# A change to a kernel

A Trainium2 kernel in Tile. Each change is traced through the code before it is run; then its result is given, and at the end why.

## The inputs

From the reference program:

~~~python
D_MODEL = 2048
BATCH = 1
SEQ = 512
DEPTH = 1
D_MIX = D_MODEL
NSA_WIDTH = D_MIX // 2
NSA_HEAD_DIM = 64
NSA_HEADS = NSA_WIDTH // NSA_HEAD_DIM
NSA_KV_HEADS = 4
NSA_GROUP = NSA_HEADS // NSA_KV_HEADS
NSA_KV_WIDTH = NSA_KV_HEADS * NSA_HEAD_DIM
CMP_BLOCK = 32
CMP_STRIDE = 16
CMP_HIDDEN = 4 * NSA_HEAD_DIM
SEL_BLOCK = 64
SEL_TOP = 8
SEL_BONUS = 1.0e4
WINDOW = 512
Q_BLOCK = 128
HGRN_WIDTH = D_MIX - NSA_WIDTH
HGRN_HEAD_DIM = 128
HGRN_HEADS = HGRN_WIDTH // HGRN_HEAD_DIM
HGRN_CHUNK = 64
EPS = 1e-6
NEG_INF = -1e30
IN_SPLITS = [NSA_WIDTH] + [NSA_KV_WIDTH] * 6 + [3 * NSA_HEADS, NSA_WIDTH] + [HGRN_WIDTH] * 4
D_IN = sum(IN_SPLITS)
kernel_name = "hymba_nsa_hgrn2_layer"
_drawn_inputs = setup_inputs
def setup_inputs(seed: int = 0) -> dict:
    key = jax.random.key(seed)
    ks = jax.random.split(key, 16)
    nrm = lambda k, shape, s: jax.random.normal(k, shape, dtype=jnp.float32) * s
    gain = lambda k, shape: 1.0 + nrm(k, shape, 0.02)
    return {
        "x": nrm(ks[0], (BATCH, SEQ, D_MODEL), 1.0),
        "norm_in": gain(ks[1], (DEPTH, D_MODEL)),
        "w_in": nrm(ks[2], (DEPTH, D_MODEL, D_IN), D_MODEL ** -0.5),
        "cmp_pe_k": nrm(ks[3], (DEPTH, CMP_BLOCK, NSA_HEAD_DIM), 0.1),
        "cmp_w1_k": nrm(ks[4], (DEPTH, CMP_BLOCK * NSA_HEAD_DIM, CMP_HIDDEN), (CMP_BLOCK * NSA_HEAD_DIM) ** -0.5),
        "cmp_w2_k": nrm(ks[5], (DEPTH, CMP_HIDDEN, NSA_HEAD_DIM), CMP_HIDDEN ** -0.5),
        "cmp_pe_v": nrm(ks[6], (DEPTH, CMP_BLOCK, NSA_HEAD_DIM), 0.1),
        "cmp_w1_v": nrm(ks[7], (DEPTH, CMP_BLOCK * NSA_HEAD_DIM, CMP_HIDDEN), (CMP_BLOCK * NSA_HEAD_DIM) ** -0.5),
        "cmp_w2_v": nrm(ks[8], (DEPTH, CMP_HIDDEN, NSA_HEAD_DIM), CMP_HIDDEN ** -0.5),
        "lower_bounds": nrm(ks[9], (DEPTH + 1, HGRN_WIDTH), 0.1),
        "nsa_out_norm": gain(ks[10], (DEPTH, NSA_WIDTH)),
        "hgrn_out_norm": gain(ks[11], (DEPTH, HGRN_WIDTH)),
        "w_out": nrm(ks[12], (DEPTH, D_MIX, D_MODEL), D_MIX ** -0.5),
        "final_norm": gain(ks[13], (D_MODEL,)),
    }
def setup_inputs(seed=0):
    import zlib
    import numpy as np
    out = dict(_drawn_inputs(seed))
    spreads = {}
    factors = {'norm_in': 2.769,
     'cmp_pe_k': 8.0,
     'nsa_out_norm': 32.608,
     'hgrn_out_norm': 31.459,
     'final_norm': 7.692,
     'cmp_pe_v': 4.57}
    for name, (base, spread) in spreads.items():
        noise = np.random.default_rng([zlib.crc32(name.encode()), seed]).standard_normal(out[name].shape)
        drawn = base * np.exp(spread * noise) if base else spread * noise
        out[name] = __import__('jax').numpy.asarray(drawn.astype(out[name].dtype))
    for name, factor in factors.items():
        out[name] = (out[name] * factor).astype(out[name].dtype)
    return out
~~~

## The kernel

This version passes the check below. Parts that the changes do not touch are left out, as marked.

~~~python
from contextlib import ExitStack
import numpy as np
import concourse.bass as bass
import concourse.tile as tile
from concourse import mybir
from concourse._compat import with_exitstack
from concourse.masks import make_identity
FP32 = mybir.dt.float32
F32R = mybir.dt.float32r
I32 = mybir.dt.int32
AF = mybir.ActivationFunctionType
ALU = mybir.AluOpType
AX = mybir.AxisListType
P = 128
S = 512
D = 2048
NT = S // P
NK = D // P
HEADS = 16
GROUPS = 4
DH = 64
HH = 8
EPS = 1e-6
BIG = 1e30
WCOLS = 1024
WBUF = 10
NSLAB = 38
PJ = 4
AHEAD = 2
FILL = (62, 62.5, 62, 41)
KWB = 4
EVA = "AD"
C_Q, C_KC, C_VC, C_KS, C_VS, C_KW, C_VW, C_GT, C_ZA = 0, 1024, 1280, 1536, 1792, 2048, 2304, 2560, 2608
C_QH, C_FH, C_IH, C_ZH = 3632, 4656, 5680, 6704
@with_exitstack
def hymba_layer(ctx: ExitStack, tc: tile.TileContext, x, norm_in, w_in, pe_k, w1_k, w2_k,
                pe_v, w1_v, w2_v, lower_bounds, nsa_norm, hgrn_norm, w_out, final_norm, out):
    nc = tc.nc
    x2 = x.rearrange("b t d -> (b t) d")
    out2 = out.rearrange("b t d -> (b t) d")
    w_in2 = w_in.rearrange("l d c -> (l d) c")
    w_out2 = w_out.rearrange("l d c -> (l d) c")
    const = ctx.enter_context(tc.tile_pool(name="const", bufs=1))
    big = ctx.enter_context(tc.tile_pool(name="big", bufs=1))
    slab = ctx.enter_context(tc.tile_pool(name="slab", bufs=NSLAB))
    small = ctx.enter_context(tc.tile_pool(name="small", bufs=2))
    psum = ctx.enter_context(tc.tile_pool(name="psum", bufs=1, space=bass.MemoryType.PSUM))
    cnt = [0, 0]
    def nm(s):
        cnt[0] += 1
        return f"{s}_{cnt[0]}"
    def sl(dt=FP32):
        return slab.tile([P, 512], dt, name=nm("s"), tag="s")
    def b8(tag, dt=FP32):
        return big.tile([P, 2048], dt, name=nm(tag), tag=tag, bufs=1)
    def b4(tag, bufs, dt=FP32):
        return big.tile([P, WCOLS], dt, name=nm(tag), tag=tag, bufs=bufs)
    def pj():
        return psum.tile([P, 512], FP32, name=nm("pj"), tag="pj", bufs=PJ)
    def ps_lp():
        return psum.tile([P, 512], FP32, name=nm("lp"), tag="lp", bufs=2)
    def ps_tp():
        return psum.tile([P, 512], FP32, name=nm("tp"), tag="tp", bufs=1)
    def ps_ot():
        return psum.tile([P, 512], FP32, name=nm("ot"), tag="ot", bufs=1)
    def sm(n, tag, dt=FP32, bufs=2):
        return small.tile([P, n], dt, name=nm(tag), tag=tag, bufs=bufs)
    def run(*gens):
        st = [[g, t, 0.0] for g, t in gens]
        while st:
            e = min(st, key=lambda e: e[2] / e[1])
            try:
                c = next(e[0])
                e[2] = max([o[2] / o[1] for o in st if o is not e]) * e[1] + 1e-6 if c is None else e[2] + c
            except StopIteration:
                st.remove(e)
    def chain(*gens):
        for g in gens:
            yield from g
    def upto(gen, cost):
        while cost > 0:
            c = next(gen, None)
            if c is None:
                return
            cost -= c
            yield c
    ident = const.tile([P, P], FP32, name="ident")
    make_identity(nc, ident)
    def rsqrt(ss, n, inv, tag, bufs=2):
        a = sm(n, tag + "a", bufs=bufs)
        nc.vector.tensor_scalar(a, ss, inv, EPS, ALU.mult, ALU.add)
        yi = sm(n, tag + "i", I32, bufs=bufs)
        nc.vector.tensor_scalar(yi, a.bitcast(I32), 1, None, ALU.logical_shift_right)
        nc.vector.tensor_scalar(yi, yi, -1, 0x5F3759DF, ALU.mult, ALU.add)
        y = yi.bitcast(FP32)
        t = sm(n, tag + "t", bufs=bufs)
        for _ in range(3):
            nc.vector.tensor_tensor(t, y, y, ALU.mult)
            nc.vector.tensor_tensor(t, t, a, ALU.mult)
            nc.vector.tensor_scalar(t, t, -0.5, 1.5, ALU.mult, ALU.add)
            nc.vector.tensor_tensor(y, y, t, ALU.mult)
        return y
    warm = const.tile([1, 1], FP32, name="warm")
    nc.vector.memset(warm, 0.0)
    nc.scalar.activation(warm, warm, AF.Exp)
    rows_g = const.tile([16, P], FP32, name="rows_g")
    nc.sync.dma_start(out=rows_g, in_=norm_in.rearrange("l (k d) -> (l k) d", d=P))
    def load_raw(src, k0, kt, c0, c, eng=None):
        raw = b4("w", WBUF)[:, 0:kt * c].rearrange("p (k c) -> p k c", k=kt)
        (eng or nc.sync).dma_start(out=raw, in_=src[k0 * P:(k0 + kt) * P, c0:c0 + c].rearrange("(k p) c -> p k c", p=P))
        return raw
    FIRST = ((0, 2), (2, 2), (4, 4), (8, 4), (12, 4))
    xt, first_w = [], []
# ... lines 114 to 124 left out
    rows = const.tile([64, P], FP32, name="rows")
    for r0, src in ((0, lower_bounds.rearrange("l (h d) -> (l h) d", d=P)),
                    (16, pe_k.rearrange("l (u i) d -> (l u) (i d)", i=2)),
                    (32, pe_v.rearrange("l (u i) d -> (l u) (i d)", i=2)),
                    (48, nsa_norm.rearrange("l (h d) -> (l h) d", d=P)),
                    (56, hgrn_norm.rearrange("l (h d) -> (l h) d", d=P))):
# ... lines 131 to 133 left out
    col = const.tile([P, 80], FP32, name="col")
# ... lines 135 to 140 left out
    def split(src_ps, g, hi, lo):
        nc.scalar.mul(hi, src_ps, g)
        nc.vector.scalar_tensor_tensor(lo, src_ps, g, hi.bitcast(FP32), ALU.mult, ALU.subtract)
    def x_turn(c):
        k0, kt = FIRST[c]
        for k in range(kt):
            kk = k0 + k
            tps = (ps_lp, ps_tp, pj, ps_lp, ps_ot, pj)[kk % 6]()
            for t in range(NT):
                nc.tensor.transpose(tps[:, t * P:(t + 1) * P], xt[c][t][:, k * P:(k + 1) * P], ident)
            split(tps, col[:, kk:kk + 1], hT[0][kk], hT[1][kk])
    ss_in = const.tile([P, NT, 5], FP32, name="ss_in")
    def x_squares(c):
        n = FIRST[c][1] * P
        for t in range(NT):
            junk = sl()
            nc.scalar.activation(junk[:, 0:n], xt[c][t], AF.Square, accum_out=ss_in[:, t, c:c + 1])
    rs = const.tile([P, 2, NT], FP32, name="rs")
    rs_bc = const.tile([P, 512], FP32, name="rs_bc")
    def x_norm():
        ss = sm(NT, "ss")
        nc.vector.tensor_reduce(ss, ss_in, AX.X, ALU.add)
        nc.vector.tensor_copy(rs[:, 0, :], rsqrt(ss, NT, 1.0 / D, "rx"))
        nc.vector.tensor_scalar(rs[:, 1, :], rs[:, 0, :], 0.5, None, ALU.mult)
        bp = ps_tp()
        for t in range(NT):
            nc.tensor.transpose(bp[:, t * P:(t + 1) * P], rs[:, 0, t:t + 1].broadcast_to([P, P]), ident)
        nc.scalar.copy(rs_bc, bp)
    lbt = const.tile([P, 4, 8], FP32, name="lbt")
# ... lines 170 to 185 left out
    dist = const.tile([P, 512], FP32, name="dist")
    nc.gpsimd.iota(dist, pattern=[[-1, 512]], base=384, channel_multiplier=1,
                   allow_small_or_imprecise_dtypes=True)
    mbias = const.tile([P, 512], FP32, name="mbias")
# ... lines 190 to 192 left out
    distc = const.tile([P, NT, 32], FP32, name="distc")
    nc.gpsimd.iota(distc, pattern=[[P, NT], [-16, 32]], base=-31, channel_multiplier=1,
                   allow_small_or_imprecise_dtypes=True)
    maskc = const.tile([P, NT, 32], FP32, name="maskc")
# ... lines 197 to 199 left out
    keepc = const.tile([P, NT, 32], FP32, name="keepc")
# ... lines 201 to 204 left out
    hmask = const.tile([P, 8, 128], I32, name="hmask")
    for m in hmf:
        nc.gpsimd.memset(m, 1.0)
    def window(v, h, step, lo, width):
        nc.gpsimd.affine_select(out=v, in_=v, pattern=[[0, 2], [-step, P // step], [0, h]], compare_op=ALU.is_ge,
                                fill=0.0, base=-lo, channel_multiplier=1)
        nc.gpsimd.affine_select(out=v, in_=v, pattern=[[0, 2], [step, P // step], [0, h]], compare_op=ALU.is_ge,
                                fill=0.0, base=lo + width - 1, channel_multiplier=-1)
# ... lines 213 to 216 left out
    for i in range(2):
        nc.gpsimd.tensor_copy(hmask[:, 4 * i:4 * i + 4, :].rearrange("p a b -> p (a b)"), hmf[i])
    def load_w(src, k0, kt, c0, c, wt=None, raw=None):
        if raw is None:
            raw = load_raw(src, k0, kt, c0, c)
        if wt is None:
            wt = (b4("w", WBUF, F32R), b4("w", WBUF, F32R))
        hi, lo = [w[:, 0:kt * c].rearrange("p (k c) -> p k c", k=kt) for w in wt]
        nc.scalar.copy(hi, raw)
        nc.vector.tensor_tensor(lo, raw, hi.bitcast(FP32), ALU.subtract)
        return hi, lo
# ... lines 228 to 230 left out
        def prepare(c):
            w = load_w(w_in2, FIRST[c][0], FIRST[c][1], C_KC, 256, raw=first_w[c])
            x_turn(c)
            return w
# ... lines 235 to 249 left out
    def proj_fm(acc, c0, c):
# ... lines 251 to 254 left out
        for k0 in range(0, NK, kt):
            hi, lo = load_w(w_in2, k0, kt, c0, c)
            for j in range(n):
                for k in range(kt):
# ... lines 259 to 264 left out
                    if k % 4 == 3 or k == kt - 1:
                        yield mm * (k % 4 + 1)
    def proj_tm(acc, src, aT, c0, c, done=None):
        kt = WCOLS // c
        acc += [pj() for _ in range(NT)]
        mm = 0.215 * 3 * c / 512
        groups = [[(k0, min(kt, NK - k0))] for k0 in range(0, NK, kt)]
        if len(groups) > 2:
            groups[-2:] = [groups[-2] + groups[-1]]
        for gr in groups:
            end = sum(gr[-1])
            while end > len(aT[0]):
                yield None
            ws = [load_w(src, k0, n, c0, c) for k0, n in gr]
            for t in range(NT):
                o = acc[t][:, 0:c]
                for (k0, n), (hi, lo) in zip(gr, ws):
                    for k in range(n):
                        kk = k0 + k
                        ah, al = aT[0][kk][:, t * P:(t + 1) * P], aT[1][kk][:, t * P:(t + 1) * P]
                        nc.tensor.matmul(o, ah, hi[:, k, :], start=kk == 0, stop=False)
                        nc.tensor.matmul(o, al, hi[:, k, :], start=False, stop=False)
                        nc.tensor.matmul(o, ah, lo[:, k, :], start=False, stop=kk == NK - 1)
                if done is not None and end == NK:
                    done(t, acc[t])
                yield mm * (end - gr[0][0])
    kc_hi = const.tile([P, P], F32R, name="kc_hi")
    kc_lo = const.tile([P, P], F32R, name="kc_lo")
# ... lines 293 to 317 left out
    def compress(blk, w1, w2, is_k):
        w1h = []
        for u0 in range(0, 16, 4):
            w = b4("w", WBUF).rearrange("p (u c) -> p u c", u=4)
            nc.sync.dma_start(out=w, in_=w1[0, u0 * P:(u0 + 4) * P, :].rearrange("(u p) c -> p u c", p=P))
            w1h.append(w)
            if u0 == 0:
                w2t = sl()[:, 0:256].rearrange("p (f a d) -> p f a d", f=2, a=2)
                for a in range(2 if is_k else 1):
                    nc.sync.dma_start(out=w2t[:, :, a, :], in_=w2[0].rearrange("(f p) d -> p f d", p=P))
                h1p = [ps_lp(), ps_lp()]
            for u in range(u0, u0 + 4):
                for hf in range(2):
                    nc.tensor.matmul(h1p[hf][:, 0:P], w[:, u % 4, hf * P:(hf + 1) * P],
                                     blk[u // 4][:, (u % 4) * P:(u % 4 + 1) * P], start=u == 0, stop=u == 15)
            yield 1.7
        h1 = sl()
        a, b = h1[:, 0:256], h1[:, 256:512]
        for hf in range(2):
            nc.scalar.copy(a[:, hf * P:(hf + 1) * P], h1p[hf][:, 0:P])
        nc.vector.tensor_tensor(b, a, a, ALU.mult)
        nc.vector.tensor_scalar(b, b, 0.044715, 1.0, ALU.mult, ALU.add)
        nc.vector.tensor_tensor(b, b, a, ALU.mult)
        nc.scalar.activation(b, b, AF.Tanh, scale=float(np.sqrt(2.0 / np.pi)))
        nc.vector.scalar_tensor_tensor(b, b, 1.0, a, ALU.add, ALU.mult)
        yield 1.0
        cp = ps_tp()
        if is_k:
            for hf in range(2):
                nc.tensor.matmul(cp[:, 0:P], w2t[:, hf].rearrange("p a d -> p (a d)"), b[:, hf * P:(hf + 1) * P],
                                 start=hf == 0, stop=hf == 1)
            nc.scalar.mul(kc_hi, cp[:, 0:P], 0.5)
            nc.vector.scalar_tensor_tensor(kc_lo, cp[:, 0:P], 0.5, kc_hi.bitcast(FP32), ALU.mult, ALU.subtract)
        else:
            br = [sl(), sl()]
            for hf in range(2):
                nc.scalar.copy(br[hf].rearrange("p (g r n) -> p g r n", g=4, r=4),
                               b[:, hf * P:(hf + 1) * P].rearrange("p (g n) -> p g n", g=4).unsqueeze(2)
                               .broadcast_to([P, 4, 4, 32]))
            yield 0.5
            for g in range(4):
                for hf in range(2):
                    nc.tensor.matmul(cp[:, g * DH:(g + 1) * DH], br[hf][:, g * P:(g + 1) * P], w2t[:, hf, 0, :],
                                     start=hf == 0, stop=hf == 1)
            for r in range(4):
                pr = slice(r * 32, (r + 1) * 32)
                for i in range(2):
                    dst = vc_bd[i].rearrange("p (g c) -> p g c", g=2)[pr, :, r * DH:(r + 1) * DH]
                    src = cp[pr, i * P:(i + 1) * P].rearrange("p (g d) -> p g d", g=2)
                    if i:
                        nc.vector.tensor_scalar(dst, src, 0.5, None, ALU.mult)
                    else:
                        nc.scalar.mul(dst, src, 0.5)
        yield 0.5
    def split_dma(acc_ps, scale, dsts):
        f, hi, lo = sl(), sl(F32R), sl(F32R)
        nc.vector.scalar_tensor_tensor(f, acc_ps, scale, rs_bc, ALU.mult, ALU.mult)
        nc.scalar.copy(hi, f)
        nc.vector.tensor_tensor(lo, f, hi.bitcast(FP32), ALU.subtract)
        for dst, half_, part, half in dsts:
            src = (hi, lo)[part]
            nc.sync.dma_start(out=dst[half_ * 64:half_ * 64 + 64, :].bitcast(FP32),
                              in_=src[half * 64:half * 64 + 64, :].bitcast(FP32))
    kd = [[None, None] for _ in range(GROUPS)]
    q2 = [None] * HEADS
    def make_kd(g2, b):
        acc = []
        yield from proj_fm(acc, (C_KS, C_KW)[b] + g2 * P, P)
        if b == 0:
            t = [sl(F32R) for _ in range(4)]
            v = t
        else:
            t = [small.tile([P, 544], F32R, name=nm("kw"), tag="kw", bufs=KWB) for _ in range(4)]
            v = [a[:, 32:544] for a in t]
            for i in range(4):
                g = 2 * g2 + i // 2
                src = (kc_hi, kc_lo)[i % 2]
                nc.gpsimd.tensor_copy(t[i][:, 0:32], src[:, g * 32:(g + 1) * 32].bitcast(FP32))
        split_dma(acc[0], 1.0, [(v[0], 0, 0, 0), (v[0], 1, 0, 0), (v[1], 0, 1, 0), (v[1], 1, 1, 0),
                                (v[2], 0, 0, 1), (v[2], 1, 0, 1), (v[3], 0, 1, 1), (v[3], 1, 1, 1)])
        kd[2 * g2][b], kd[2 * g2 + 1][b] = t[0:2], t[2:4]
    def make_q(p):
        acc = []
        yield from proj_fm(acc, C_Q + p * P, P)
        qe, qo = sl(F32R), sl(F32R)
        split_dma(acc[0], -DH ** -0.5, [(qe, 0, 0, 0), (qe, 1, 1, 0), (qo, 0, 0, 1), (qo, 1, 1, 1)])
        q2[2 * p], q2[2 * p + 1] = qe, qo
    v_tok = [sl() for _ in range(NT)]
    gates = const.tile([P, NT, 48], FP32, name="gates")
    def vs_done(t, acc):
        nc.scalar.mul(v_tok[t][:, 0:256], acc[:, 0:256], rs[:, 0, t:t + 1])
    def vw_done(t, acc):
        nc.scalar.mul(v_tok[t][:, 256:512], acc[:, 0:256], rs[:, 0, t:t + 1])
        nc.scalar.activation(gates[:, t, :], acc[:, 256:304], AF.Tanh, scale=rs[:, 1, t:t + 1])
        nc.vector.tensor_scalar(gates[:, t, :], gates[:, t, :], 0.5, 0.5, ALU.mult, ALU.add)
    o_nsa = [None] * 8
    ycs = {}
    def slope(h):
        return float(np.float32(2.0 ** (-8.0 * (h + 1) / 16)))
    def head_setup(h):
        g, r = h // 4, h % 4
        if h % 2 == 0:
            o_nsa[h // 2] = sl()
        if r == 0:
            ycs[g] = sl()
        yv = ycs[g].rearrange("p (i r n) -> p i r n", i=4, r=4)[:, :, r, :]
        nc.gpsimd.tensor_scalar(yv, distc, slope(h), None, ALU.mult)
        nc.gpsimd.tensor_tensor(yv, yv, maskc, ALU.add)
        bias = sl()
        nc.vector.scalar_tensor_tensor(bias, dist, slope(h), mbias, ALU.mult, ALU.add)
        return {"h": h, "yv": yv, "bias": bias, "ls": sm(8, "ls", bufs=3), "pt": [[None] * 3 for _ in range(2)]}
    def scores(e, i, b):
        h, yv = e["h"], e["yv"]
        n = (i + 1) * P
        qs = q2[h][:, i * P:(i + 1) * P]
        kh, kl = kd[h // 4][b]
        lp = ps_lp()
        w = 32 if b == 1 and i < 3 else 0
        f = 0 if b == 0 or i < 3 else 32
        nc.tensor.matmul(lp[:, 0:n + w], qs, kh[:, f:f + n + w], start=True, stop=False)
        nc.tensor.matmul(lp[:, 0:n + w], qs, kl[:, f:f + n + w], start=False, stop=True)
        if b == 1 and i == 0:
            q3 = q2[h][:, 3 * P:4 * P]
            nc.tensor.matmul(lp[:, 160:192], q3, kh[:, 0:32], start=True, stop=False)
            nc.tensor.matmul(lp[:, 160:192], q3, kl[:, 0:32], start=False, stop=True)
        y = sl()
        mn = sm(1, "mn", bufs=6)
        nc.vector.tensor_tensor_reduce(out=y[:, 0:n], in0=e["bias"][:, 384 - i * P:512], in1=lp[:, w:w + n],
                                       scale=1.0, scalar=3e38, op0=ALU.add, op1=ALU.min, accum_out=mn)
        if b == 1 and i == 0:
            nc.vector.tensor_tensor(yv[:, 0:4:3, :], yv[:, 0:4:3, :],
                                    lp[:, 0:320].rearrange("p (a c) -> p a c", a=2)[:, :, 0:32], ALU.add)
        elif w:
            nc.vector.tensor_tensor(yv[:, i, :], yv[:, i, :], lp[:, 0:32], ALU.add)
        nc.scalar.activation(y[:, 0:n], y[:, 0:n], AF.Exp, bias=mn, scale=-1.0,
                             accum_out=e["ls"][:, 2 * i + b:2 * i + b + 1])
        return y
    def flip(e, i, b, y):
        n = (i + 1) * P
        pt = e["pt"]
        tps = pj()
        for j in range(i + 1):
            nc.tensor.transpose(tps[:, j * P:(j + 1) * P], y[:, j * P:(j + 1) * P], ident)
        if i % 2 == 0:
            for c in range(1 + i // 2):
                pt[b][i // 2 + c] = sl()
        pa_, pb_, pc_ = pt[b]
        if i == 0:
            parts = [(pa_[:, 0:P], tps[:, 0:P])]
        elif i == 1:
            parts = [(pa_[:, P:3 * P], tps[:, 0:2 * P])]
        else:
            q0 = (i - 2) * P
            parts = [(pb_.rearrange("p (j c) -> p j c", j=2)[:, :, q0:q0 + P],
                      tps[:, 0:2 * P].rearrange("p (j c) -> p j c", j=2)),
                     (pc_[:, q0:q0 + (i - 1) * P], tps[:, 2 * P:n])]
        for dst, src in parts:
            cnt[1] += 1
            if EVA[cnt[1] % len(EVA)] == "A":
                nc.scalar.copy(dst, src)
            else:
                nc.vector.tensor_copy(dst, src)
    def weigh(e, i):
        g = e["h"] // 4
        if i == 1:
            e["ot"] = ps_ot()
            steps = [(0, 0, 0, 2), (1, 0, 2, 1)]
        else:
            steps = [(0, 1, 0, 2), (1, 1, 2, 2), (2, 2, 0, 2), (3, 2, 2, 1)]
        for j, pi, o0, w in steps:
            q0 = (i + 1 - w) * P
            for b in range(2):
                nc.tensor.matmul(e["ot"][b * 64:(b + 1) * 64, q0:(i + 1) * P],
                                 v_tok[j][:, b * 256 + g * DH:b * 256 + (g + 1) * DH],
                                 e["pt"][b][pi][:, o0 * P:(o0 + w) * P], start=j == 0, stop=j == i,
                                 skip_group_check=True)
    def head_out(e):
        h, ls = e["h"], e["ls"]
        ots = sl()
        nc.scalar.copy(ots, e["ot"])
        nc.vector.reciprocal(ls, ls)
        lsv = ls.rearrange("p (i b) -> p i b", b=2)
        nc.vector.tensor_tensor(lsv, lsv, gates[:, :, 3 * h + 1:3 * h + 3], ALU.mult)
        yield 0.1
        otk = ps_tp()
        for i in range(NT):
            nc.tensor.transpose(otk[:, i * P:(i + 1) * P], ots[:, i * P:(i + 1) * P], ident)
        tmp = sl()
        nc.vector.tensor_tensor(tmp.rearrange("p (a d) -> p a d", d=DH), otk.rearrange("p (a d) -> p a d", d=DH),
                                ls.unsqueeze(2).broadcast_to([P, 8, DH]), ALU.mult)
        t4 = tmp.rearrange("p (i b d) -> p i b d", i=4, b=2)
        oc = o_nsa[h // 2].rearrange("p (i r d) -> p i r d", i=4, r=2)[:, :, h % 2, :]
        nc.gpsimd.tensor_tensor(oc, t4[:, :, 0, :], t4[:, :, 1, :], ALU.add)
        yield 0.5
    def attention():
        units = [(h, i, b) for h in range(HEADS) for i in range(NT) for b in range(2)]
        es, ys_, late = {}, {}, []
        def step(gen):
            return next(gen, None)
        for u in range(len(units) + AHEAD):
            if u < len(units):
                h, i, b = units[u]
                while q2[h] is None or kd[h // 4][b] is None:
                    yield None
                if h not in es:
                    es[h] = head_setup(h)
                ys_[u] = scores(es[h], i, b)
                yield (0.24, 0.24, 0.33, 0.44)[i]
            v = u - AHEAD
            if v >= 0:
                h, i, b = units[v]
                flip(es[h], i, b, ys_.pop(v))
                yield 0.11 * (i + 1)
                if late:
                    c = next(late[0], None)
                    if c is None:
                        late.pop(0)
                    else:
                        yield c
                if b == 1 and i % 2 == 1:
                    if i == 3:
                        weigh(es[h], 1)
                        weigh(es[h], 3)
                        yield 2.5
                        late.append(head_out(es.pop(h)))
                        if h % 4 == 3:
                            late.append(attn_cmp(h // 4))
        for g in late:
            yield from g
    def attn_cmp(g):
        yc = ycs[g]
        yv = yc.rearrange("p (i r n) -> p i r n", i=4, r=4)
        y3 = yc.rearrange("p (a n) -> p a n", n=32)
        mn = sm(16, "cmn")
        nc.vector.tensor_reduce(mn, y3, AX.X, ALU.min)
        nc.vector.tensor_tensor(y3, y3, mn.unsqueeze(2).broadcast_to([P, 16, 32]), ALU.subtract)
        nc.scalar.activation(yc, yc, AF.Exp, scale=-1.0)
        nc.vector.tensor_tensor(yv, yv, keepc.unsqueeze(2).broadcast_to([P, 4, 4, 32]), ALU.mult)
        lsum = sm(16, "cls")
        nc.vector.tensor_reduce(lsum, y3, AX.X, ALU.add)
        nc.vector.tensor_scalar(lsum, lsum, 1e-30, None, ALU.max)
        nc.vector.reciprocal(lsum, lsum)
        gc = gates[:, :, 12 * g:12 * g + 12].rearrange("p i (r b) -> p i r b", b=3)
        l4 = lsum.rearrange("p (i r) -> p i r", i=4)
        nc.vector.tensor_tensor(l4, l4, gc[:, :, :, 0], ALU.mult)
        nc.vector.tensor_tensor(y3, y3, lsum.unsqueeze(2).broadcast_to([P, 16, 32]), ALU.mult)
        yield 0.5
        tps = ps_tp()
        for i in range(NT):
            nc.tensor.transpose(tps[:, i * P:(i + 1) * P], yc[:, i * P:(i + 1) * P], ident)
        pct = sl()
        nc.scalar.copy(pct, tps)
        yield 0.5
        vb = vc_bd[g // 2][:, (g % 2) * 256:(g % 2 + 1) * 256]
        for i0 in range(0, NT, 2):
            ocp = ps_tp()
            for i in range(2):
                nc.tensor.matmul(ocp[:, i * 256:(i + 1) * 256], pct[:, (i0 + i) * P:(i0 + i + 1) * P], vb,
                                 start=True, stop=True)
            for pr in range(2):
                oc = o_nsa[2 * g + pr].rearrange("p (i c) -> p i c", i=4)[:, i0:i0 + 2, :]
                nc.vector.tensor_tensor(oc, oc, ocp.rearrange("p (i c) -> p i c", i=2)[:, :, pr * P:(pr + 1) * P],
                                        ALU.add)
            yield 0.9
    o_h = [None] * HH
    def hgrn_head(hh, x0, f, vt):
# ... lines 584 to 593 left out
        def tot():
            nb = 512 // lv["h"]
            return lv["t"][:, lv["off"]:lv["off"] + nb].rearrange("p (b two) -> p b two", two=2)
        def halves(a, h, side):
            return a.rearrange("p (b two h) -> p b two h", two=2, h=h)[:, :, side, :]
        def right2(a, jp, h):
            return a[:, jp * 256:(jp + 1) * 256].rearrange("p (j b two h) -> p j b two h",
                                                           j=2, two=2, h=h)[:, :, :, 1, :]
        def bc(col_, h):
            return col_.unsqueeze(2).broadcast_to([P, 256 // h, h])
        def up_q():
            h = lv["h"]
            v = halves(qp, h, 1)
            nc.vector.tensor_tensor(v, v, bc(tot()[:, :, 0], h), ALU.mult)
        def up_k():
            h = lv["h"]
            v = halves(k, h, 0)
            nc.vector.tensor_tensor(v, v, bc(tot()[:, :, 1], h), ALU.mult)
        def up_t():
            h = lv["h"]
            tv = tot()
            nb = 512 // h
            off = 0 if h == 1 else lv["off"] + nb
            nc.vector.tensor_tensor(tt[:, off:off + nb // 2], tv[:, :, 0], tv[:, :, 1], ALU.mult)
            lv.update(t=tt, off=off, h=2 * h)
# ... lines 619 to 639 left out
        for mi, h in ((1, 2), (4, 8)):
# ... lines 641 to 649 left out
            for jp in range(2):
                nc.scalar.copy(x[jp][:, :, 64:128].rearrange("p j (b h) -> p j b h", h=2 * h), right2(qp, jp, 2 * h))
                nc.vector.tensor_tensor(
                    x[jp][:, :, 128:192].rearrange("p j (b h) -> p j b h", h=2 * h), right2(qp, jp, 2 * h),
# ... lines 654 to 657 left out
            yield 1.3
        while lv["h"] < 32:
            up_q()
            up_k()
            up_t()
        lp = ps_tp()
        for j in range(NT):
            for s in range(2):
                b0 = j * P + s * 64
                nc.tensor.matmul(lp[s * 64:s * 64 + 32, j * 32:(j + 1) * 32], k[:, b0:b0 + 32], qp[:, b0 + 32:b0 + 64],
                                 start=True, stop=True)
        d5 = dg.rearrange("p (j a w) -> p j a w", j=4, w=32)
        for s in range(2):
            nc.scalar.copy(d5[s * 64:s * 64 + 32, :, 2 * s + 1, :],
                           lp[s * 64:s * 64 + 32, 0:P].rearrange("p (j w) -> p j w", j=4))
        up_q()
        up_k()
        up_t()
        lp = ps_tp()
        for j in range(NT):
            nc.tensor.matmul(lp[0:64, j * 64:(j + 1) * 64], k[:, j * P:j * P + 64], qp[:, j * P + 64:j * P + 128],
                             start=True, stop=True)
        nc.vector.tensor_copy(dg.rearrange("p (j t) -> p j t", j=4)[0:64, :, 64:128],
                              lp[0:64, 0:256].rearrange("p (j w) -> p j w", j=4))
        up_q()
        up_k()
        up_t()
        yield 1.2
        off = lv["off"]
        tps = ps_tp()
        for j in range(3):
            nc.tensor.transpose(tps[:, j * P:(j + 1) * P], k[:, j * P:(j + 1) * P], ident)
        kt = sl()
        nc.scalar.copy(kt[:, 0:384], tps[:, 0:384])
        yield 0.6
        def v(j):
            return vt[j][:, (hh % 4) * P:(hh % 4 + 1) * P]
        sp = ps_lp()
        for j in range(3):
            nc.tensor.matmul(sp[:, j * P:(j + 1) * P], kt[:, j * P:(j + 1) * P], v(j), start=True, stop=True)
        st = sl()
        nc.scalar.copy(st[:, 0:P], sp[:, 0:P])
        for j in (1, 2):
            nc.vector.scalar_tensor_tensor(st[:, j * P:(j + 1) * P], st[:, (j - 1) * P:j * P], tt[:, off + j:off + j + 1],
                                           sp[:, j * P:(j + 1) * P], ALU.mult, ALU.add)
        yield 0.7
        op = ps_ot()
        for i in range(NT):
            ob = op[:, i * P:(i + 1) * P]
            nc.tensor.matmul(ob, dg[:, i * P:(i + 1) * P], v(i), start=True, stop=i == 0)
            if i:
                nc.tensor.matmul(ob, qp[:, i * P:(i + 1) * P], st[:, (i - 1) * P:i * P], start=False, stop=True)
        o = sl()
        nc.scalar.copy(o, op)
        o_h[hh] = o
        yield 1.5
    hq, hf_, hv = {}, {}, {}
    def hgrn_v(c):
        hv[c] = [sl() for _ in range(NT)]
        def done(t, acc):
            nc.scalar.mul(hv[c][t], acc, rs[:, 0, t:t + 1])
        yield from proj_tm([], w_in2, hT, C_IH + c * 512, 512, done)
    def hgrn_qf(c):
        hq[c], hf_[c] = [], []
        acc = []
        yield from proj_fm(acc, C_QH + c * 256, 256)
        for a in range(2):
            x0 = [sl()[:, 0:384].rearrange("p (j c) -> p j c", j=2) for _ in range(2)]
            for jp in range(2):
                cs = slice(jp * 256, (jp + 1) * 256)
                nc.vector.tensor_tensor(x0[jp][:, :, 0:P], acc[a][:, cs].rearrange("p (j t) -> p j t", j=2),
                                        rs_bc[:, cs].rearrange("p (j t) -> p j t", j=2), ALU.mult)
            hq[c].append(x0)
        acc = []
        yield from proj_fm(acc, C_FH + c * 256, 256)
        for a in range(2):
            f = sl()
            nc.vector.tensor_tensor(f, acc[a], rs_bc, ALU.mult)
            nc.scalar.activation(f, f, AF.Tanh, scale=0.5)
            hf_[c].append(f)
    mT = [[], []]
    def gate_chunk(zc, o_list, nh, sz):
        nh4 = 4 * nh
        d = P // nh
        ss = sm(4 * nh4, "oss")
        for a, o in enumerate(o_list):
            sq = sl()
# ... lines 745 to 752 left out
        if zc < 2:
            m = [[sl(F32R) for _ in range(4)] for _ in range(2)]
        else:
            m = [[t[:, k * 512:(k + 1) * 512] for k in range(4)]
                 for t in (b8(f"hh{zc - 2}", F32R), b8(f"hl{zc - 2}", F32R))]
        def flip_m(a):
            tps = ps_tp()
            for i in range(NT):
                nc.tensor.transpose(tps[:, i * P:(i + 1) * P], o_list[a][:, i * P:(i + 1) * P], ident)
            c = 64 + 4 * zc + a
            split(tps, col[:, c:c + 1], m[0][a], m[1][a])
            mT[0].append(m[0][a])
            mT[1].append(m[1][a])
        for a, o in enumerate(o_list):
            for i in range(NT):
# ... lines 768 to 776 left out
    def z_proj(c0, sz):
        def done(t, acc):
            th = sl()
            nc.scalar.activation(th, acc, AF.Tanh, scale=rs[:, 1, t:t + 1])
            nc.vector.scalar_tensor_tensor(th, th, 1.0, acc, ALU.add, ALU.mult)
            sz.append(th)
        yield from proj_tm([], w_in2, hT, c0, 512, done)
    KC, VC = [], []
    with tc.manual_schedule(engines={mybir.EngineType.PE, mybir.EngineType.Activation, mybir.EngineType.DVE}):
        first_proj(KC)
    consts()
    x_norm()
    kblk = blocks(KC, 32)
    run((proj_fm(VC, C_VC, 256), 1))
    run((proj_tm([], w_in2, hT, C_VS, 256, vs_done), 21), (compress(kblk, w1_k, w2_k, True), 10))
    vblk = blocks(VC, 48)
    run((chain(proj_tm([], w_in2, hT, C_VW, 304, vw_done), make_kd(0, 0), make_kd(0, 1), make_q(0)), 56),
        (compress(vblk, w1_v, w2_v, False), 20))
    fill = [make_q(1), make_q(2), make_kd(1, 0), make_q(3), make_kd(1, 1)] + [make_q(p) for p in range(4, 8)]
    run((attention(), 160), (chain(*fill, hgrn_qf(0)), 135))
    run((hgrn_v(0), 41))
    sz = [[] for _ in range(4)]
    fill = chain(hgrn_qf(1), hgrn_v(1), hgrn_qf(2), hgrn_qf(3), z_proj(C_ZA, sz[0]), z_proj(C_ZA + 512, sz[1]))
    for c, t in enumerate(FILL):
        run((chain(*[hgrn_head(2 * c + a, hq[c][a], hf_[c][a], hv[c // 2]) for a in range(2)]), 17),
            (upto(fill, t), t))
    run((fill, 41), (gate_chunk(0, o_nsa[0:4], 2, sz[0]), 10.5))
    run((z_proj(C_ZH, sz[2]), 41), (gate_chunk(1, o_nsa[4:8], 2, sz[1]), 10.5))
    run((z_proj(C_ZH + 512, sz[3]), 41), (gate_chunk(2, o_h[0:4], 1, sz[2]), 10.5))
    ys = [[None] * 4 for _ in range(NT)]
    yss = const.tile([P, NT, 5], FP32, name="yss")
    fns = []
    def out_done(c):
        def done(t, acc):
            y = sl()
            nc.sync.dma_start(out=y, in_=x2[t * P:(t + 1) * P, c * 512:(c + 1) * 512])
            nc.vector.tensor_tensor(y, y, acc, ALU.add)
            junk = sl()
            nc.scalar.activation(junk, y, AF.Square, accum_out=yss[:, t, c:c + 1])
            nc.gpsimd.tensor_tensor(y, y, fns[c], ALU.mult)
            ys[t][c] = y
        return done
    def last_weights(lo, hi):
        for i in range(lo, hi):
            if i < 4:
                if i % 2 == 0:
                    pair = b8(f"hh{2 + i // 2}", F32R), b8(f"hl{2 + i // 2}", F32R)
                wt = [a[:, (i % 2) * 1024:(i % 2 + 1) * 1024] for a in pair]
            else:
                wt = None
            last_w.append(load_w(w_out2, 2 * i, 2, 1536, 512, wt))
            yield 1.0
    def last_chunk():
        for t in range(NT):
            y, junk = sl(), sl()
            nc.sync.dma_start(out=y, in_=x2[t * P:(t + 1) * P, 1536:2048])
            ys[t][3] = y
            a, pre = sm(3, "la"), sm(1, "lp")
            for h, cs in enumerate((slice(0, 256), slice(256, 512)) if t == NT - 1 else (slice(0, 512),)):
                acc = pj()
                for k in range(NK):
                    ah, al = mT[0][k][:, t * P:(t + 1) * P], mT[1][k][:, t * P:(t + 1) * P]
                    hi, lo = [w[:, k % 2, cs] for w in last_w[k // 2]]
                    nc.tensor.matmul(acc[:, cs], ah, hi, start=k == 0, stop=False)
                    nc.tensor.matmul(acc[:, cs], al, hi, start=False, stop=False)
                    nc.tensor.matmul(acc[:, cs], ah, lo, start=False, stop=k == NK - 1)
                nc.vector.tensor_tensor(y[:, cs], y[:, cs], acc[:, cs], ALU.add)
                nc.scalar.activation(junk[:, cs], y[:, cs], AF.Square, accum_out=yss[:, t, 3 + h:4 + h])
                last = 3 + h
            nc.vector.tensor_reduce(pre, yss[:, t, 0:last], AX.X, ALU.add)
            nc.vector.tensor_scalar(pre, pre, 1.0 / D, EPS, ALU.mult, ALU.add)
            v, g, u = [a[:, i:i + 1] for i in range(3)]
            nc.vector.tensor_scalar(v, yss[:, t, last:last + 1], 1.0 / D, pre, ALU.mult, ALU.add)
            nc.vector.tensor_scalar(g.bitcast(I32), v.bitcast(I32), 1, None, ALU.logical_shift_right)
            nc.vector.tensor_scalar(g.bitcast(I32), g.bitcast(I32), -1, 0x5F3759DF, ALU.mult, ALU.add)
            nc.vector.tensor_scalar(v, v, -0.5, None, ALU.mult)
            for _ in range(3):
                nc.vector.scalar_tensor_tensor(u, g, g, v, ALU.mult, ALU.mult)
                nc.vector.scalar_tensor_tensor(g, u, 1.5, g, ALU.add, ALU.mult)
            for c in (1, 0, 2, 3):
                y = ys[t][c]
                if c == 3:
                    nc.vector.scalar_tensor_tensor(y, y, g, fns[3], ALU.mult, ALU.mult)
                elif c == 1:
                    nc.vector.tensor_scalar(y, y, g, None, ALU.mult)
                else:
                    nc.scalar.mul(y, y, g)
                nc.sync.dma_start(out=out2[t * P:(t + 1) * P, c * 512:(c + 1) * 512], in_=y)
    last_w = []
    for c in range(3):
        f = sl()
        nc.sync.dma_start(out=f, in_=final_norm.unsqueeze(0)[:, c * 512:(c + 1) * 512].partition_broadcast(P))
        fns.append(f)
        p = proj_tm([], w_out2, mT, c * 512, 512, out_done(c))
        if c == 0:
            run((p, 41), (gate_chunk(3, o_h[4:8], 1, sz[3]), 17))
        elif c == 1:
            run((p, 1))
        else:
            f = sl()
            nc.sync.dma_start(out=f, in_=final_norm.unsqueeze(0)[:, 1536:2048].partition_broadcast(P))
            fns.append(f)
            run((p, 41), (last_weights(0, 4), 5))
            run((last_weights(4, 8), 1))
    last_chunk()
    import concourse.tile as _t
    print('FREE', _t.free_sbuf_bytes_per_partition(tc))
_INS = ["x", "norm_in", "w_in", "cmp_pe_k", "cmp_w1_k", "cmp_w2_k", "cmp_pe_v", "cmp_w1_v", "cmp_w2_v",
        "lower_bounds", "nsa_out_norm", "hgrn_out_norm", "w_out", "final_norm"]
_OUTS = [((1, S, D), "float32")]
def kernel(**inputs):
    import concourse.bacc as _bacc
    from concourse.bass_utils import run_bass_kernel_spmd as _run
    nc = _bacc.Bacc("TRN2", target_bir_lowering=False, num_devices=1)
    arrays, args = {}, []
    for name in _INS:
        a = np.ascontiguousarray(inputs[name])
        arrays[f"in_{name}_dram"] = a
        args.append(nc.dram_tensor(f"in_{name}_dram", a.shape, mybir.dt.from_np(a.dtype), kind="ExternalInput").ap())
    for i, (shape, dtype) in enumerate(_OUTS):
        dt = mybir.dt.from_np(np.dtype(dtype))
        args.append(nc.dram_tensor(f"out_{i}_dram", shape, dt, kind="ExternalOutput").ap())
    with tile.TileContext(nc) as tc:
        hymba_layer(tc, *args)
    r = _run(nc, [arrays], core_ids=[0])
    return r.results[0]["out_0_dram"]
~~~

## The check

Each version is built for the chip and then run in the instruction-level simulator with its race detector on. The run must end, and the outputs must be finite and agree with the reference within bounds. A version can fail by a data race, a semaphore race, a deadlock, NaN or inf, wrong values, a read of memory that it has not written, or a refusal by the build. The simulator fills memory that was never written with NaN and refuses most reads of bytes that still belong to an earlier tile. Tile gives a tile its slot at its first write; tiles of one tag take their slots in the order in which the code first writes them, while other ready work may be reordered; a deadlock over slots is found when the kernel is built.

## Change 1, to the kernel above

~~~diff
--- before.py
+++ after.py
@@ -24,7 +24,8 @@
 BIG = 1e30
 WCOLS = 1024
 WBUF = 10
-NSLAB = 38
+NSLAB = 25
+NLATE = 13
 PJ = 4
 AHEAD = 2
 FILL = (62, 62.5, 62, 41)
@@ -51,6 +52,9 @@
         return f"{s}_{cnt[0]}"
     def sl(dt=FP32):
         return slab.tile([P, 512], dt, name=nm("s"), tag="s")
+    space = {}
+    def late():
+        return space["late"].tile([P, 512], FP32, name=nm("l"), tag="l", bufs=NLATE)
     def b8(tag, dt=FP32):
         return big.tile([P, 2048], dt, name=nm(tag), tag=tag, bufs=1)
     def b4(tag, bufs, dt=FP32):
@@ -387,12 +391,13 @@
             t = [sl(F32R) for _ in range(4)]
             v = t
         else:
-            t = [small.tile([P, 544], F32R, name=nm("kw"), tag="kw", bufs=KWB) for _ in range(4)]
-            v = [a[:, 32:544] for a in t]
+            t = [small.tile([P, 672], F32R, name=nm("kw"), tag="kw", bufs=KWB) for _ in range(4)]
+            v = [a[:, 160:672] for a in t]
             for i in range(4):
                 g = 2 * g2 + i // 2
                 src = (kc_hi, kc_lo)[i % 2]
-                nc.gpsimd.tensor_copy(t[i][:, 0:32], src[:, g * 32:(g + 1) * 32].bitcast(FP32))
+                nc.gpsimd.tensor_copy(t[i][:, 0:P], kd[g][0][i % 2][:, 0:P].bitcast(FP32))
+                nc.gpsimd.tensor_copy(t[i][:, P:160], src[:, g * 32:(g + 1) * 32].bitcast(FP32))
         split_dma(acc[0], 1.0, [(v[0], 0, 0, 0), (v[0], 1, 0, 0), (v[1], 0, 1, 0), (v[1], 1, 1, 0),
                                 (v[2], 0, 0, 1), (v[2], 1, 0, 1), (v[3], 0, 1, 1), (v[3], 1, 1, 1)])
         kd[2 * g2][b], kd[2 * g2 + 1][b] = t[0:2], t[2:4]
@@ -425,71 +430,70 @@
         nc.gpsimd.tensor_tensor(yv, yv, maskc, ALU.add)
         bias = sl()
         nc.vector.scalar_tensor_tensor(bias, dist, slope(h), mbias, ALU.mult, ALU.add)
-        return {"h": h, "yv": yv, "bias": bias, "ls": sm(8, "ls", bufs=3), "pt": [[None] * 3 for _ in range(2)]}
+        pt = space["pt"].tile([P, 2, 1664], FP32, name=nm("pt"), tag="pt", bufs=2)
+        return {"h": h, "yv": yv, "bias": bias, "ls": sm(8, "ls", bufs=3), "pt": pt}
+    def soften(e, i, b, y, lp):
+        n = (i + 1) * P
+        mn = sm(1, "mn", bufs=6)
+        nc.vector.tensor_tensor_reduce(out=y, in0=e["bias"][:, 384 - i * P:512], in1=lp,
+                                       scale=1.0, scalar=3e38, op0=ALU.add, op1=ALU.min, accum_out=mn)
+        return mn
+    def expo(e, i, b, y, mn):
+        nc.scalar.activation(y, y, AF.Exp, bias=mn, scale=-1.0, accum_out=e["ls"][:, 2 * i + b:2 * i + b + 1])
     def scores(e, i, b):
         h, yv = e["h"], e["yv"]
         n = (i + 1) * P
         qs = q2[h][:, i * P:(i + 1) * P]
+        lp = ps_lp()
+        y = sl()
+        if b is None:
+            kh, kl = kd[h // 4][1]
+            nc.tensor.matmul(lp[:, 0:288], qs, kh[:, 0:288], start=True, stop=False)
+            nc.tensor.matmul(lp[:, 0:288], qs, kl[:, 0:288], start=False, stop=True)
+            q3 = q2[h][:, 3 * P:4 * P]
+            nc.tensor.matmul(lp[:, 288:320], q3, kh[:, P:160], start=True, stop=False)
+            nc.tensor.matmul(lp[:, 288:320], q3, kl[:, P:160], start=False, stop=True)
+            mns = [soften(e, 0, c, y[:, c * P:(c + 1) * P], lp[:, c * 160:c * 160 + P]) for c in range(2)]
+            nc.vector.tensor_tensor(yv[:, 0:4:3, :], yv[:, 0:4:3, :],
+                                    lp[:, 0:448].rearrange("p (a c) -> p a c", c=32)[:, 4:14:5, :], ALU.add)
+            for c in range(2):
+                expo(e, 0, c, y[:, c * P:(c + 1) * P], mns[c])
+            return y
         kh, kl = kd[h // 4][b]
-        lp = ps_lp()
         w = 32 if b == 1 and i < 3 else 0
-        f = 0 if b == 0 or i < 3 else 32
+        f = 0 if b == 0 else 160 - w
         nc.tensor.matmul(lp[:, 0:n + w], qs, kh[:, f:f + n + w], start=True, stop=False)
         nc.tensor.matmul(lp[:, 0:n + w], qs, kl[:, f:f + n + w], start=False, stop=True)
-        if b == 1 and i == 0:
-            q3 = q2[h][:, 3 * P:4 * P]
-            nc.tensor.matmul(lp[:, 160:192], q3, kh[:, 0:32], start=True, stop=False)
-            nc.tensor.matmul(lp[:, 160:192], q3, kl[:, 0:32], start=False, stop=True)
-        y = sl()
-        mn = sm(1, "mn", bufs=6)
-        nc.vector.tensor_tensor_reduce(out=y[:, 0:n], in0=e["bias"][:, 384 - i * P:512], in1=lp[:, w:w + n],
-                                       scale=1.0, scalar=3e38, op0=ALU.add, op1=ALU.min, accum_out=mn)
-        if b == 1 and i == 0:
-            nc.vector.tensor_tensor(yv[:, 0:4:3, :], yv[:, 0:4:3, :],
-                                    lp[:, 0:320].rearrange("p (a c) -> p a c", a=2)[:, :, 0:32], ALU.add)
-        elif w:
+        mn = soften(e, i, b, y[:, 0:n], lp[:, w:w + n])
+        if w:
             nc.vector.tensor_tensor(yv[:, i, :], yv[:, i, :], lp[:, 0:32], ALU.add)
-        nc.scalar.activation(y[:, 0:n], y[:, 0:n], AF.Exp, bias=mn, scale=-1.0,
-                             accum_out=e["ls"][:, 2 * i + b:2 * i + b + 1])
+        expo(e, i, b, y[:, 0:n], mn)
         return y
     def flip(e, i, b, y):
-        n = (i + 1) * P
         pt = e["pt"]
         tps = pj()
-        for j in range(i + 1):
+        nb = 2 if b is None else i + 1
+        for j in range(nb):
             nc.tensor.transpose(tps[:, j * P:(j + 1) * P], y[:, j * P:(j + 1) * P], ident)
-        if i % 2 == 0:
-            for c in range(1 + i // 2):
-                pt[b][i // 2 + c] = sl()
-        pa_, pb_, pc_ = pt[b]
-        if i == 0:
-            parts = [(pa_[:, 0:P], tps[:, 0:P])]
-        elif i == 1:
-            parts = [(pa_[:, P:3 * P], tps[:, 0:2 * P])]
+        src = tps[:, 0:nb * P].rearrange("p (j c) -> p j c", c=P)
+        if b is None:
+            dst = pt[:, :, 0:P]
         else:
-            q0 = (i - 2) * P
-            parts = [(pb_.rearrange("p (j c) -> p j c", j=2)[:, :, q0:q0 + P],
-                      tps[:, 0:2 * P].rearrange("p (j c) -> p j c", j=2)),
-                     (pc_[:, q0:q0 + (i - 1) * P], tps[:, 2 * P:n])]
-        for dst, src in parts:
-            cnt[1] += 1
-            if EVA[cnt[1] % len(EVA)] == "A":
-                nc.scalar.copy(dst, src)
-            else:
-                nc.vector.tensor_copy(dst, src)
-    def weigh(e, i):
+            dst = pt[:, b, 0:1536].rearrange("p (j c) -> p j c", c=384)[:, 0:nb, i * P:(i + 1) * P] if i < 3 else \
+                pt[:, b, 128:1664].rearrange("p (j c) -> p j c", c=384)[:, :, 256:384]
+        cnt[1] += 1
+        if EVA[cnt[1] % len(EVA)] == "A":
+            nc.scalar.copy(dst, src)
+        else:
+            nc.vector.tensor_copy(dst, src)
+    def weigh(e):
         g = e["h"] // 4
-        if i == 1:
-            e["ot"] = ps_ot()
-            steps = [(0, 0, 0, 2), (1, 0, 2, 1)]
-        else:
-            steps = [(0, 1, 0, 2), (1, 1, 2, 2), (2, 2, 0, 2), (3, 2, 2, 1)]
-        for j, pi, o0, w in steps:
-            q0 = (i + 1 - w) * P
+        e["ot"] = ps_ot()
+        for j in range(NT):
             for b in range(2):
-                nc.tensor.matmul(e["ot"][b * 64:(b + 1) * 64, q0:(i + 1) * P],
+                nc.tensor.matmul(e["ot"][b * 64:(b + 1) * 64, j * P:512],
                                  v_tok[j][:, b * 256 + g * DH:b * 256 + (g + 1) * DH],
-                                 e["pt"][b][pi][:, o0 * P:(o0 + w) * P], start=j == 0, stop=j == i,
+                                 e["pt"][:, b, j * 512:384 * j + 512], start=j == 0, stop=j == 3,
                                  skip_group_check=True)
     def head_out(e):
         h, ls = e["h"], e["ls"]
@@ -510,39 +514,37 @@
         nc.gpsimd.tensor_tensor(oc, t4[:, :, 0, :], t4[:, :, 1, :], ALU.add)
         yield 0.5
     def attention():
-        units = [(h, i, b) for h in range(HEADS) for i in range(NT) for b in range(2)]
-        es, ys_, late = {}, {}, []
+        units = [(h, i, b) for h in range(HEADS) for i in range(NT) for b in ((0, 1) if i else (None,))]
+        es, ys_, behind = {}, {}, []
         def step(gen):
             return next(gen, None)
         for u in range(len(units) + AHEAD):
             if u < len(units):
                 h, i, b = units[u]
-                while q2[h] is None or kd[h // 4][b] is None:
+                while q2[h] is None or kd[h // 4][1] is None:
                     yield None
                 if h not in es:
                     es[h] = head_setup(h)
                 ys_[u] = scores(es[h], i, b)
-                yield (0.24, 0.24, 0.33, 0.44)[i]
+                yield (0.4, 0.24, 0.33, 0.44)[i]
             v = u - AHEAD
             if v >= 0:
                 h, i, b = units[v]
                 flip(es[h], i, b, ys_.pop(v))
-                yield 0.11 * (i + 1)
-                if late:
-                    c = next(late[0], None)
+                yield 0.11 * max(i + 1, 2)
+                if behind:
+                    c = next(behind[0], None)
                     if c is None:
-                        late.pop(0)
+                        behind.pop(0)
                     else:
                         yield c
-                if b == 1 and i % 2 == 1:
-                    if i == 3:
-                        weigh(es[h], 1)
-                        weigh(es[h], 3)
-                        yield 2.5
-                        late.append(head_out(es.pop(h)))
-                        if h % 4 == 3:
-                            late.append(attn_cmp(h // 4))
-        for g in late:
+                if b == 1 and i == 3:
+                    weigh(es[h])
+                    yield 2.5
+                    behind.append(head_out(es.pop(h)))
+                    if h % 4 == 3:
+                        behind.append(attn_cmp(h // 4))
+        for g in behind:
             yield from g
     def attn_cmp(g):
         yc = ycs[g]
@@ -707,13 +709,13 @@
             nc.tensor.matmul(ob, dg[:, i * P:(i + 1) * P], v(i), start=True, stop=i == 0)
             if i:
                 nc.tensor.matmul(ob, qp[:, i * P:(i + 1) * P], st[:, (i - 1) * P:i * P], start=False, stop=True)
-        o = sl()
+        o = late()
         nc.scalar.copy(o, op)
         o_h[hh] = o
         yield 1.5
     hq, hf_, hv = {}, {}, {}
     def hgrn_v(c):
-        hv[c] = [sl() for _ in range(NT)]
+        hv[c] = [late() for _ in range(NT)]
         def done(t, acc):
             nc.scalar.mul(hv[c][t], acc, rs[:, 0, t:t + 1])
         yield from proj_tm([], w_in2, hT, C_IH + c * 512, 512, done)
@@ -793,7 +795,9 @@
     run((chain(proj_tm([], w_in2, hT, C_VW, 304, vw_done), make_kd(0, 0), make_kd(0, 1), make_q(0)), 56),
         (compress(vblk, w1_v, w2_v, False), 20))
     fill = [make_q(1), make_q(2), make_kd(1, 0), make_q(3), make_kd(1, 1)] + [make_q(p) for p in range(4, 8)]
-    run((attention(), 160), (chain(*fill, hgrn_qf(0)), 135))
+    with tc.tile_pool(name="pt", bufs=2) as space["pt"]:
+        run((attention(), 160), (chain(*fill, hgrn_qf(0)), 135))
+    space["late"] = ctx.enter_context(tc.tile_pool(name="late", bufs=NLATE))
     run((hgrn_v(0), 41))
     sz = [[] for _ in range(4)]
     fill = chain(hgrn_qf(1), hgrn_v(1), hgrn_qf(2), hgrn_qf(3), z_proj(C_ZA, sz[0]), z_proj(C_ZA + 512, sz[1]))
~~~

### Trace

1. Hunks in order.
- `NSLAB` 38→25, `NLATE = 13`.
- `late()` draws [P,512] tiles, tag `l`, from a pool stored in `space`.
- `make_kd`: `kw` tiles 544→672 columns; two gpsimd copies (128 columns of `kd[g][0]`, 32 compressed columns).
- `head_setup`, `soften`, `expo`, `scores`: one [P,2,1664] `pt` tile per head; merged unit `b is None` for i=0.
- `flip`, `weigh`: new `pt` indices, `ot` written once per j.
- `attention`: new unit list, `late` list renamed `behind`.
- `hgrn_head` output and `hv` tiles move from tag `s` to tag `l`.
- The driver opens the `pt` pool around attention, then the `late` pool.

2. New `kw` layout. Columns 0:128 are the first `ks` block, 128:160 compressed keys, 160:672 window keys. `v = [a[:, 160:672] ...]` has 512 columns, as before. Is `kd[g][0]` set before the copy? In phase 3, `make_kd(0, 0)` precedes `make_kd(0, 1)`; in `fill`, `make_kd(1, 0)` comes before `make_kd(1, 1)`. For g = 2*g2 + i//2, `kd[g][0][i % 2]` is hi or lo of the same group. The tiles' DMA writes precede the read in code, and Tile adds the wait. Both operands are SBUF, legal for gpsimd.

3. Merged scores. `kh[:, 0:288]` gives lp 0:128 selected, 128:160 compressed for q block 0, 160:288 window. The extra matmuls write 288:320 with `kh[:, P:160]`. `soften` reads `lp[:, c*160:c*160+P]`, that is 0:128 and 160:288. The yv add views 448 columns as 14 groups of 32 and takes `4:14:5`, groups 4 and 9, columns 128:160 and 288:320. All selected columns are written. The second `start=True` clears has_written bits over the bank, not data (PSUM page of the Trainium skill), and the first group has finished. Correct values.

4. Other units. i=1, b=1: w=32, f=128, columns 128:416, compressed first and then 256 window columns. i=2: 128:544, 416 output columns. i=3: w=0, f=160, columns 160:672. b=0: f=0, n columns. At most 512 fp32, one bank. The wait on `kd[...][1]` alone is enough because slot 1 is assigned after slot 0.

5. `pt` indices. For i<3 block j lands at 384j+128i; for i=3 at 128+384j+256 = 384j+384, the same formula. `weigh` reads 512j : 384j+512, which begins at i=j and ends at i=3. j=0: 0:512. j=1: 512:896. j=3: 1536:1664, the last columns. Everything read was written: i=0 through `pt[:, :, 0:P]`, the rest per b. In `ot`, j=0 starts all 512 columns of a partition half, and later j accumulate on the suffix. The two b halves occupy disjoint quadrants. This closes.

6. Space. `pt` takes 2*13312 = 26624 bytes and `late` 13*2048 = 26624, successively; `slab` gives up 13*2048 = 26624. `kw` grows by 4*512 = 2048. The full total cannot be formed because some allocations are left out.

7. Do 13 late slots suffice? `hv[0]` takes 4, `hv[1]` 4, and heads 0 to 3 write 4: 12. Head 4's output takes slot 13; head 5's needs a release, and `hv[0]` is last read by head 3, earlier in code. Afterwards at most 4+8 = 12 are live. This closes.

8. Do 25 `s` slots suffice in attention? Late in head 10, when `make_q(6)` splits: v_tok 4, `vc_bd` 1, ks 4, q2 2, o_nsa 5 (first written in `head_out`), yc 1, bias 1, y 3, and hi, lo, qe, qo 4: 25. Near `hgrn_qf(0)`'s x0: v_tok 4, `vc_bd` 1, ks 2, q2 1, o_nsa 7, yc 1, bias 1, y 3, x0 4: 24. Tight, but no excess is shown. `hgrn_head`'s temporaries are partly left out and not judged.

9. Do 25 suffice at the output projection? The relocation moved `o_h` and `hv`, but other long-lived `s` tiles remain. `if zc < 2: m = [[sl(F32R) for _ in range(4)] for _ in range(2)]` gives 8 tiles for zc=0 and 8 for zc=1. `mT[0].append(m[0][a])` and `mT[1].append(m[1][a])` keep them. `proj_tm([], w_out2, mT, ...)` reads all sixteen k for every chunk, and `last_chunk` reads `mT[0][k]` and `mT[1][k]` up to t=3. So 16 slots stay held until the final token block.

10. On top come the results. `out_done` is untouched: `y = sl()`, stored in `ys[t][c] = y`, 4 per chunk. These are read again only in `last_chunk`, by the scaling and the output DMA.
- After c=0: 16 + 4 = 20 held.
- c=1: `fns[1]` is the 21st. t=0 to 2 add y: 24, each with a temporary `junk`, making 25 at t=2. t=3's y is the 25th and its `junk` needs a 26th.
- c=2: even ignoring all temporaries, 16 + 12 = 28 tiles would be live.

11. Can any of these 25 be released first? The 16 m tiles have readers in c=2 and `last_chunk`. The eight y tiles have readers in `last_chunk`. `fns[1]` still has `nc.gpsimd.tensor_tensor(y, y, fns[c], ALU.mult)` for t=3, traced after the `junk` activation; were that multiply to run first and free a slot, c=2 would still need `fns[2]` and four more y tiles, with 24 held. First writes of tag `s` are in code order, and the readers that would release a slot come after tiles that cannot get one. `last_chunk` depends on `ys[t][2]` and `yss`. With 38 slots, 16 + 12 + fns[3] + y + junk = 31 fitted, so the old constant covered exactly what the new one does not. `late` serves only `o_h` and `hv`, so it gives no relief here.

12. Weighing. Attention indexing, PSUM use and the late pool are sound. The shortage of `s` slots in output chunks 1 and 2 is independent of the schedule: 28 long-lived tiles against 25 slots. The forecast is a slot deadlock found when the kernel is built. The smaller risk is the 2048 byte growth, which could be a space refusal if free space was below it.

Verdict before the run: it deadlocks (chance of passing: 4 in 100).

### Result

The version deadlocked.

~~~text
DeadlockException: Deadlock detected!
Tile s_1592_8668 (needed by I-8669, InstActivation from kernel.py::819) is waiting for a slot of tag 's' of pool 'slab' (bufs=25); all of that tag's slots are held by s_1392_7249, s_1393_7250, s_1394_7251, s_1395_7252, s_1396_7253, s_1397_7254, s_1398_7255, s_1399_7256, s_1425_7452, s_1426_7453, s_1427_7454, s_1428_7455, s_1429_7456, s_1430_7457, s_1431_7458, s_1432_7459, s_1548_8341, s_1550_8359, s_1552_8377, s_1554_8395, s_1556_8401, s_1585_8611, s_1587_8629, s_1589_8647, s_1591_8665.
Tile pj_1655_8992 (needed by I-8993, InstMatmult from kernel.py::844) is waiting for a slot of tag 'pj' of pool 'psum' (bufs=4); all of that tag's slots are held by pj_1595_8675, pj_1596_8676, pj_1597_8677, pj_1598_8678.
If the tiles on a line above must be live at the same time, raise bufs= for their tag or give some of them another tag.
  line 903, in kernel: with tile.TileContext(nc) as tc:
~~~

## Trying a fix

Steps 10 and 11 found this: `s_1592_8668` matches the fourth `junk` of chunk 1, and the 25 holders match 16 `m` tiles, four `y` of chunk 0, `fns[1]` and four `y` of chunk 1. The `pj` line follows from it. The output `y` tiles need room outside `slab`.

~~~diff
--- before.py
+++ after.py
@@ -813,5 +813,5 @@
     def out_done(c):
         def done(t, acc):
-            y = sl()
+            y = late()
             nc.sync.dma_start(out=y, in_=x2[t * P:(t + 1) * P, c * 512:(c + 1) * 512])
             nc.vector.tensor_tensor(y, y, acc, ALU.add)
~~~

Chunk 0 holds four `o_h` and four `y` in `late`; once `gate_chunk(3)` ends, three chunks need 12 of 13 slots. `slab` keeps 16 `m` tiles, at most four `fns`, and `y` and `junk` of `last_chunk`: 22 of 25 with one token block in flight. No bytes are added. The likeliest trouble is something the deadlock hid, such as wrong values, though the attention layout recounts cleanly. Chance of passing: 88 in 100.

The patched version passed the check.

The run confirms that 25 `slab` slots and 13 `late` slots hold every phase and that the values agree; it was not run on a chip. It does not settle the forecast's peak of 22, which assumes one token block in flight and does not cover chunk 0: there `slab` can hold the 16 `m` tiles, the four of `sz[3]`, `fns[0]` and more than one `sq`, 23 or more. The patch cures the fault for the check with one line, keeps both pools and constants, and gives up only spare `late` slots. The printed lines show no other place that needs the move.

## Why change 1 failed

The live tiles of a tag may not exceed its `bufs`; the lifetimes in the code and the holders in the message decide the case. `ys[t][c] = y` keeps each result until `last_chunk`, and 38 slots had covered that demand beside the `m` tiles. The wait for a `pj` slot in `last_chunk` is a knock-on: chunk 2's four accumulators cannot drain while its `y` tiles have no slots.

On a chip. The build stops while the instructions are being ordered, so no program exists and nothing reaches a chip.

The trace in hindsight. Steps 9 to 11 decided it and hold, and the 28 and 31 recount correctly. The head and the phase that step 8 pairs with each `make_q` rest on the interleaving, whose costs lie partly in left-out `proj_fm`, so that step was a guess. The patched version keeps 25 slots and settles that attention fits. Its pass also settles step 6's doubt about the 2048 bytes by which `kw` grows, and shows that step 7's 13 late slots suffice even with the `y` tiles added.

To carry over. When a change shrinks a shared tag and moves some of its tiles to another pool, recount the tag's live tiles in every phase, especially results stored in lists and read only at the end, plus the temporaries that live beside them.
